# A change to a kernel

A Trainium2 kernel in raw Bass. Each change is traced through the code before it is run; then its result is given, and at the end why.

## The inputs

From the reference program:

~~~python
D_MODEL = 2048
BATCH = 1
SEQ = 256
DEPTH = 1
GRID_W = 64
CTX_LEN = 256
RWKV_HEADS = 16
RWKV_HEAD_DIM = 64
RWKV_WIDTH = RWKV_HEADS * RWKV_HEAD_DIM
DECAY_LORA = 96
ICL_LORA = 96
GATE_LORA = 64
RWKV_GN_EPS = 64e-5
GLA_HEADS = 4
GLA_KEY_DIM = 128
GLA_VAL_DIM = 256
GLA_QK_WIDTH = GLA_HEADS * GLA_KEY_DIM
GLA_V_WIDTH = GLA_HEADS * GLA_VAL_DIM
GLA_GATE_LORA = 16
GLA_TAU = 16.0
GLA_CHUNK = 64
GLA_NORM_EPS = 1e-5
D_FF_RAW = -(-8 * D_MODEL // 3)
D_FF = -(-D_FF_RAW // 256) * 256
NORM_EPS = 1e-6
RWKV_SPLITS = (RWKV_WIDTH, RWKV_WIDTH, RWKV_WIDTH, DECAY_LORA, DECAY_LORA, ICL_LORA, ICL_LORA, GATE_LORA)
GLA_SPLITS = (GLA_QK_WIDTH, GLA_QK_WIDTH, GLA_V_WIDTH, GLA_V_WIDTH, GLA_GATE_LORA, GLA_GATE_LORA)
RWKV_IN = sum(RWKV_SPLITS)
MIX_IN = RWKV_IN + sum(GLA_SPLITS)
N_IN = MIX_IN + 2 * D_MODEL
kernel_name = 'hybrid_rwkv7_gla_gated_dit_block'
~~~

The reference program's inputs, by name, type and shape:

~~~text
x: float32 [1, 256, 2048]
c: float32 [1, 2048]
ctx: float32 [1, 256, 2048]
c_ctx: float32 [2048]
ada_w: float32 [1, 2048, 12288]
ada_b: float32 [1, 12288]
norm_pre_mix: float32 [1, 2048]
norm_post_mix: float32 [1, 2048]
norm_pre_ffn: float32 [1, 2048]
norm_post_ffn: float32 [1, 2048]
w_in: float32 [1, 2048, 10720]
shift_mu: float32 [1, 3520]
rwkv_w0: float32 [1, 2, 1024]
rwkv_w2: float32 [1, 2, 96, 1024]
rwkv_a0: float32 [1, 2, 1024]
rwkv_a2: float32 [1, 2, 96, 1024]
rwkv_g2: float32 [1, 64, 1024]
rwkv_k_k: float32 [1, 1024]
rwkv_k_a: float32 [1, 1024]
rwkv_r_k: float32 [1, 16, 64]
rwkv_ln_g: float32 [1, 1024]
rwkv_ln_b: float32 [1, 1024]
w_rwkv_up: float32 [1, 1024, 2048]
gla_alpha_up: float32 [1, 2, 16, 512]
gla_alpha_b: float32 [1, 2, 512]
gla_norm_g: float32 [1, 1024]
w_gla_up: float32 [1, 1024, 2048]
w_out: float32 [1, 2048, 2048]
ffn_w_gate: float32 [1, 2048, 5632]
ffn_w_up: float32 [1, 2048, 5632]
ffn_w_down: float32 [1, 5632, 2048]
~~~

## The kernel

This version passes the check below. Parts that the changes do not touch are left out, as marked.

~~~python
import math
from contextlib import ExitStack
import concourse.bass as bass
from concourse import mybir
D = 2048
SEQ = 256
CTX = 256
GRID_W = 64
GRID_H = SEQ // GRID_W
RH, RD = 16, 64
RW = RH * RD
LORA = 96
GLORA = 64
GH, GK, GV = 4, 128, 256
GQW, GVW = GH * GK, GH * GV
GLR = 16
FF = 5632
P = 128
KT = D // P
TOK = CTX + SEQ
RWKV_IN = 3 * RW + 4 * LORA + GLORA
MIX_IN = RWKV_IN + 2 * GQW + 2 * GVW + 2 * GLR
PAIRS = RW // P
C = 64
NCH = TOK // C
# ... lines 26 to 63 left out
def hybrid_block(nc, A, out):
# ... lines 65 to 87 left out
    shared_d = dram("rwkv_kk_v_scratch", (P, 2 * PAIRS, TOK))
    r_d = dram("rwkv_r_scratch", (P, PAIRS, SEQ))
    dir_d = dram("rwkv_dir_scratch", (2, P, 3 * PAIRS, TOK))
# ... lines 91 to 93 left out
    def alloc(stack, name, shape, dt=f32):
        return stack.enter_context(nc.sbuf_tensor(name, shape, dt))
# ... lines 96 to 98 left out
    with top:
# ... lines 100 to 110 left out
        class Raw:
# ... lines 112 to 118 left out
            def close(self):
# ... lines 120 to 184 left out
        def bodies(eng, n, body, peel):
            first = 1 if peel else 0
# ... lines 187 to 226 left out
def phase_inputs(nc, A, env):
    alloc, psum, sem, col = (env[k] for k in ("alloc", "psum", "sem", "col"))
# ... lines 229 to 248 left out
        q, at = COL[name], 0
# ... lines 250 to 282 left out
    with ExitStack() as st:
        prow = alloc(st, "prow", [P, PROWS, P])
        xt = alloc(st, "xt", [P, 2, D])
# ... lines 286 to 304 left out
        tokens = [(xt[:, 0], A["ctx"][0, 0:P, :]), (xt[:, 1], A["ctx"][0, P:2 * P, :]),
# ... lines 306 to 494 left out
def phase_w_in(nc, A, env):
    alloc, psum, sem, Ring = (env[k] for k in ("alloc", "psum", "sem", "Ring"))
# ... lines 497 to 506 left out
    with ExitStack() as st:
        ring = Ring(st, "p", env["raw"], LATE * P // 512 * 4)
        stage = alloc(st, "stage", [P, 2, 2, TOK])
# ... lines 510 to 686 left out
        alloc, sem = env["alloc"], env["sem"]
# ... lines 688 to 725 left out
class Gates:
# ... lines 727 to 729 left out
        nc, alloc = env["nc"], env["alloc"]
# ... lines 731 to 735 left out
        alloc, sem = env["alloc"], env["sem"]
        self.first, self.tiles, self.banks = first, tiles, banks
        self.stage = alloc(st, f"{tag}_gate_stage", [P, self.STAGES, SEQ])
# ... lines 739 to 742 left out
    def close(self):
# ... lines 744 to 747 left out
        at = MIX_IN + P * (self.first + t)
        eng.dma_start(self.raw[:, t % 2].rearrange("p (k n) -> p k n", k=KT), self.w[:, :, at:at + P])\
           .then_inc(self.landed[t % 2], 16)
    def multiply(self, pe, at, count):
        for m in range(at, at + count):
            t, k = m // KT, m % KT
            nb = len(self.banks)
            if k == 0:
                if t >= nb:
                    pe.wait_ge(self.copied, t - nb + 1)
                pe.wait_ge(self.landed[t % 2], 16 * ((self.first + t) // 2 + 1))
# ... lines 759 to 762 left out
    def copy(self, act, t):
# ... lines 764 to 767 left out
        act.activation(self.stage[:, s], self.banks[t % len(self.banks)][:, 0:SEQ], ACT.Copy).then_inc(self.copied, 1)
# ... lines 769 to 775 left out
def phase_rwkv_pre(nc, A, out, env):
    alloc, psum, sem, col, px = (env[k] for k in ("alloc", "psum", "sem", "col", "px"))
    shared_d, r_d, dir_d, post_d = (env[k] for k in ("shared_d", "r_d", "dir_d", "post_d"))
# ... lines 779 to 795 left out
    s_lw, s_u, s_nak, s_kd, s_ks = (sem(f"r_{n}") for n in
# ... lines 797 to 802 left out
    with ExitStack() as st:
# ... lines 804 to 816 left out
        kmix = alloc(st, "kmix", [P, 2, TOK])
# ... lines 818 to 820 left out
        sh = alloc(st, "sh", [P, 3, 2, TOK])
        rr = alloc(st, "rr", [P, 3, SEQ])
        sg = alloc(st, "sg", [P, 2, 2, 2, TOK])
        dr = alloc(st, "dr", [P, 2, 2, 3, TOK])
        u = alloc(st, "u", [P, 2, 2, TOK])
        ks = alloc(st, "ks", [P, 2, SEQ])
# ... lines 827 to 833 left out
        lead, per = 32, (KT * gates.tiles - 32) // PAIRS
        def finished(j):
            return [t for t in range(gates.tiles) if lead + per * j < KT * (t + 1) <= lead + per * (j + 1)]
        with nc.Block() as block:
            @block.sync
            def _(sp):
# ... lines 840 to 845 left out
                def load(j):
# ... lines 847 to 853 left out
                    sp.dma_start(rpad[:, j % 2, 1:SEQ + 1], px[T_R + j, :, CTX:]).then_inc(s_in[j % 2], 16)
                def store(j):
# ... lines 856 to 862 stand in the diff
                    sp.wait_ge(s_kd, 2 * (j + 1))
                    sp.wait_ge(s_lw, 2 * (j + 1))
                    for d in range(2):
                        sp.dma_start(dir_d[d].rearrange("p (a j) t -> p a j t", a=3)[:, :, j, :], dr[:, b, d])\
# ... lines 867 to 875 left out
                for j in range(PAIRS):
                    if j + 2 < PAIRS:
# ... lines 878 to 883 left out
                for b in range(2):
                    sp.wait_ge(s_st[b], 16 * N_ST * PAIRS // 2)
                for n in range(3):
                    sp.wait_ge(s_sh[n], 32 * ((PAIRS + 2 - n) // 3))
            @block.gpsimd
            def _(pool):
# ... lines 890 to 905 left out
                for j in range(PAIRS):
# ... lines 907 to 909 left out
                    for d in range(2):
# ... lines 911 to 914 left out
                        if j >= 2:
                            pool.wait_ge(s_kd, 2 * (j - 1))
# ... lines 917 to 921 left out
            def _(act):
                act.wait_ge(s_lx, 80)
                for n in range(5):
                    act.activation(lmid[:, n], lpad[:, n, :, 1:SEQ + 1], ACT.Copy,
                                   scale=one_minus_mu[0:LORA, 24 + n:25 + n]).then_inc(s_mid, 1)
# ... lines 927 to 931 left out
                def middle(j):
# ... lines 933 to 936 left out
                    for n, m in enumerate((PAIRS + j, 2 * PAIRS + j)):
                        act.activation(mid[:, b, n], pad[:, b, n, :, 1:SEQ + 1], ACT.Copy,
                                       scale=one_minus_mu[:, m:m + 1])
                    act.activation(rmid[:, b, :], rpad[:, b, 1:SEQ + 1], ACT.Copy, scale=one_minus_mu[:, j:j + 1])\
                       .then_inc(s_mk, 1)
                def gate(j):
# ... lines 943 to 945 left out
                    act.activation(post[:, j % 2, 1, :], pgate, ACT.Copy).then_inc(s_post, 1)
                middle(0)
                middle(1)
                for j in range(PAIRS):
# ... lines 950 to 960 left out
                    for d in range(2):
                        for w, name in enumerate(("rwkv_w0", "rwkv_a0")):
                            act.wait_ge(s_z, 4 * j + 2 * d + w + 1)
                            act.activation(sg[:, b, w, d, :], pz[2 * w + d][:], ACT.Sigmoid,
                                           bias=col(name, d * PAIRS + j)).then_inc(s_sg, 1)
# ... lines 966 to 973 left out
            def _(pe):
# ... lines 975 to 977 left out
                for j in range(PAIRS):
# ... lines 979 to 996 left out
                    pe.matmul(pgate[:, 0:SEQ], g2[:, at], lx[0:GLORA, 4, CTX:], start=True, stop=True).then_inc(s_bp, 1)
            @block.vector
            def _(dve):
# ... lines 1000 to 1011 left out
                def mix(j):
# ... lines 1013 to 1027 left out
                    dve.tensor_scalar(kx[:, b, :], kmix[:, b, :], col("rwkv_k_k", j), None, ALU.mult).then_inc(s_kx, 1)
                mix(0)
                for j in range(PAIRS):
                    b, b3 = j % 2, j % 3
                    if j + 1 < PAIRS:
                        mix(j + 1)
                    dve.wait_ge(s_ss, j + 1)
                    dve.tensor_scalar(nrm[:, b, :], pss[:], 1e-24, None, ALU.max).then_inc(s_mx, 1)
                    if j >= 2:
# ... lines 1037 to 1048 stand in the diff
                    dve.wait_ge(s_nrm, j + 1)
                    dve.reciprocal(nrm[:, b, :], nrm[:, b, :]).then_inc(s_inv, 1)
                    dve.wait_ge(s_inv, j + 1)
# ... lines 1052 to 1058 stand in the diff
def phase_rwkv_scan(nc, A, out, env, y_sum, yb, raw):
    alloc, psum, sem = (env[k] for k in ("alloc", "psum", "sem"))
    shared_d, r_d, dir_d, yb_d = (env[k] for k in ("shared_d", "r_d", "dir_d", "yb_d"))
    U8 = PAIRS
    GROW = 5
    names = {}
    def sm(name, d):
        if (name, d) not in names:
            names[name, d] = sem(f"s_{name}_{'fb'[d]}")
# ... lines 1068 to 1081 stand in the diff
        q12 = pair_of("q12", [U8, 2, C])
        first = pair_of("first", [U8, C])
        grown = pair_of("grown", [U8, C])
        turned = pair_of("turned", [U8, C])
# ... lines 1086 to 1099 stand in the diff
        refs = alloc(st, "refs", [P, 2])
        pa = [psum(st, f"pa{d}", 2 * U8 * C) for d in range(2)]
        pb = [psum(st, f"pb{d}", 2 * U8 * C) for d in range(2)]
        BANK = 512
        gates = env["gates"].begin(st, env, "s", 2 * KT - Gates.SCAN, Gates.SCAN,
                                   [pb[1][:, n * BANK:(n + 1) * BANK] for n in range(2)])
        STRICT, INCL, LOWER, LEVEL = range(4)
        HEAD = [slice(0, C), slice(C, P)]
        def flat(t):
            return t[:].rearrange("p u c -> p (u c)")
        def quads(t):
            return t.rearrange("p (b u) c -> p b u c", b=2)
        def by_parity(t):
            return t.rearrange("p (u b) c -> p b u c", b=2)
        def over_units(t):
            return t.unsqueeze(1).unsqueeze(1).broadcast_to([P, 2, U8 // 2, C])
        def mask(n, d):
            return over_units(masks[:, d, n, :])
# ... lines 1118 to 1125 stand in the diff
        def by_feature(p, j, h, part=0):
            at = (j % 2) * BANK + part * (BANK // 2) + (j // 2) * C
            return p[HEAD[h], at:at + C]
# ... lines 1129 to 1137 stand in the diff
            return (pb if l % 2 else pa)[d]
        LAST = NCH - 1
        HALVES = [(c, d) for c in range(NCH) for d in range(2)]
        def latent(c):
            return c >= CTX // C
        def first_latent(c):
            return c == CTX // C
        def adds(c):
            return c >= NCH - 2
        def at_token(c, d):
            return (c - 4) * C if d == 0 else (LAST - c) * C
        def run(step):
            def go(name, at, *which):
                if at and name in step:
                    step[name](*at, *which)
            go("prepare", HALVES[0])
            go("forward", HALVES[0])
            for n in range(len(HALVES) + 2):
                d = n % 2
                now = HALVES[n] if n < len(HALVES) else None
                last = HALVES[n - 2] if n >= 2 else None
                lev = HALVES[n - 1] if 1 <= n <= len(HALVES) else None
# ... lines 1160 to 1172 left out
                if early:
                    go("prepare", ahead)
                    go("forward", ahead)
                go("output", last)
                go("prepare3", now)
                go("state", last)
                go("grow", lev, 3)
                go("stage", lev, 4)
                go("scores1", now)
                go("scores2", now)
                go("grow", lev, 4)
                go("scores3", now)
                go("close", lev)
                go("ends", now)
                go("open", now)
                go("own_part", lev)
# ... lines 1189 to 1209 stand in the diff
                        sp.dma_start(masks[:], A["scan_masks"]).then_inc(sm("masks", 0), 16)
                    if c == 2 and d == 0:
# ... lines 1212 to 1215 left out
                    if latent(c):
                        if not first_latent(c):
                            sp.wait_ge(sm("q2", d), c - 4)
# ... lines 1219 to 1222 left out
            def _(dve):
                dve.memset(keep[:], 1.0).then_inc(sm("init", 0), 1)
                dve.wait_ge(sm("init", 0), 1)
                dve.memset(keep[:].rearrange("p (u c) -> p u c", u=U8)[:, :, 0:1], 0.0).then_inc(sm("init", 0), 1)
                for n, v in ((0, REF), (1, -REF)):
# ... lines 1228 to 1240 stand in the diff
                    dve.wait_ge(sm("in", d), c * 16 + 16)
# ... lines 1242 to 1252 stand in the diff
                    dve.wait_ge(sm("e2", d), c + 1)
                    if c:
                        dve.wait_ge(sm("rhs", d), c)
                    dve.tensor_tensor(q12[d][:, :, 0, :], kkv[d][:, 0], decays(d, 1), ALU.mult).then_inc(sm("q1", d), 1)
                def prepare3(c, d):
                    if not latent(c):
# ... lines 1259 to 1262 left out
                    dve.tensor_tensor(q12[d][:, :, 1, :], rc[d][:], decays(d, 0), ALU.mult).then_inc(sm("q2", d), 1)
                def turn(c, d, l, src):
                    dve.transpose(turned[d][:], src).then_inc(sm("turned", d), 1)
                    dve.wait_ge(sm("turned", d), c * GROW + (l + 1))
                    dve.tensor_tensor(quads(step[d][:]), quads(turned[d][:]), mask(LEVEL + l, d), ALU.mult)\
                       .then_inc(sm("step", d), 1)
                def stage(c, d, l):
                    dve.wait_ge(sm("step", d), c * GROW + l)
                    dve.wait_ge(sm("level", d), c * GROW + l)
                    turn(c, d, l, narrow(level(d, l - 1)))
                def scores1(c, d):
                    if c:
                        dve.wait_ge(sm("level", d), c * GROW)
                    else:
                        dve.wait_ge(sm("masks", 0), 16)
                    dve.wait_ge(sm("n", d), c + 1)
# ... lines 1279 to 1294 stand in the diff
                    if c:
                        dve.wait_ge(sm("k", d), c)
# ... lines 1297 to 1300 left out
                def open_(c, d):
                    dve.wait_ge(sm("first", d), c + 1)
# ... lines 1303 to 1322 stand in the diff
                    yat = y_sum[:, :, at_token(c, d):at_token(c, d) + C]
                    dve.wait_ge(sm("y", d), c - 3)
# ... lines 1325 to 1334 stand in the diff
                        act.wait_ge(sm("s12", d), c)
                    act.activation(es[d][:], b[d][:], ACT.Exp, bias=refs[:, 1:2], scale=-1.0).then_inc(sm("es", d), 1)
                def forward(c, d):
                    act.wait_ge(sm("b", d), c + 1)
                    if c:
                        act.wait_ge(sm("q1", d), c)
                    if latent(c) and not first_latent(c):
                        act.wait_ge(sm("q2", d), c - 4)
                    act.activation(decays(d, 0), b[d][:], ACT.Exp, bias=refs[:, 0:1]).then_inc(sm("e2", d), 1)
                def ends(c, d):
                    last = 0 if d else C - 1
                    if c:
                        act.wait_ge(sm("S", d), c)
                    act.activation(e_end[d][:].unsqueeze(2), b[d][:, :, last:last + 1], ACT.Exp).then_inc(sm("e_end", d), 1)
                    if (c, d) == (0, 0):
                        gates.copy(act, 0)
                def output(c, d):
                    if not latent(c) or adds(c):
                        return
                    act.wait_ge(sm("y", d), c - 3)
                    yat = y_sum[:, :, at_token(c, d):at_token(c, d) + C]
# ... lines 1356 to 1368 stand in the diff
                    if (c, d, l) == (0, 0, 4):
                        gates.copy(act, 1)
                def close(c, d):
                    act.wait_ge(sm("level", d), c * GROW + GROW)
                    act.activation(quads(grown[d][:]), narrow(level(d, GROW - 1)), ACT.Copy).then_inc(sm("grown", d), 1)
                def rhs_copy(c, d):
                    act.wait_ge(sm("rhs", d), c + 1)
# ... lines 1376 to 1384 stand in the diff
                    pool.memset(t[:], 0.0).then_inc(sm("cleared", 0), 1)
                pool.wait_ge(sm("gla_in", 0), 16)
                pool.tensor_copy(yb[:, 0], g[:]).then_inc(sm("gla_hi", 0), 1)
                pool.wait_ge(sm("gla_hi", 0), 1)
                pool.tensor_tensor(yb[:, 1], g[:], b32(yb[:, 0]), ALU.subtract).then_inc(sm("gla_lo", 0), 1)
                pool.wait_ge(sm("gla_lo", 0), 1)
# ... lines 1391 to 1397 stand in the diff
                def feat(t, j, h):
# ... lines 1399 to 1406 stand in the diff
                    return tok if l % 2 else odd_last
                def scores1(c, d):
                    if (c, d) == (0, 1):
                        pe.wait_ge(gates.copied, Gates.SCAN)
                    pe.wait_ge(sm("q1", d), c + 1)
                    pe.wait_ge(sm("s12", d), c + 1)
                    if c:
                        pe.wait_ge(sm("rhsc", d), c)
                    if latent(c) and not first_latent(c):
                        if adds(c - 1):
                            pe.wait_ge(sm("ysum", d), 1)
# ... lines 1418 to 1460 stand in the diff
                    pe.wait_ge(sm("step", d), c * GROW + (l + 1))
# ... lines 1462 to 1470 stand in the diff
                                         start=True, stop=True)
                    last.then_inc(sm("level", d), 1)
                def inverse(c, d):
# ... lines 1474 to 1488 stand in the diff
                        pe.wait_ge(sm("S", d), c)
                    pe.wait_ge(sm("own", d), c + 1)
                    for j, h in UNITS:
                        last = pe.matmul(by_token(pb[d], j, h), feat(q12[d][:, :, 0, :], j, h), feat(S[d], j, h), start=False, stop=True, skip_group_check=True)
# ... lines 1493 to 1501 stand in the diff
                        return
                    pe.wait_ge(sm("rhsc", d), c + 1)
                    for j, h in UNITS:
                        last = pe.matmul(by_feature(pb[d], j, h), feat(S[d], j, h), feat(q12[d][:, :, 1, :], j, h), start=j < 2, stop=False, skip_group_check=True)
                    last.then_inc(sm("from_state", d), 1)
# ... lines 1507 to 1534 stand in the diff
def phase_gla(nc, A, out, env):
    alloc, psum, sem, col, px = (env[k] for k in ("alloc", "psum", "sem", "col", "px"))
    ident, ones, yb_d = (env[k] for k in ("ident", "ones", "yb_d"))
    BT = SEQ // P
# ... lines 1539 to 1556 left out
    with ExitStack() as st:
# ... lines 1558 to 1567 left out
        vt = alloc(st, "g_vt", [P, 2 * BT, GVW])
# ... lines 1569 to 1574 left out
        S = [alloc(st, f"g_S{d}", [P, GH, GV]) for d in range(2)]
# ... lines 1576 to 1581 left out
        one = alloc(st, "one", [P, 1])
# ... lines 1583 to 1589 left out
        with nc.Block() as block:
            @block.sync
            def _(sp):
# ... lines 1593 to 1602 left out
                sp.dma_start(qr[:], rows(T_GQ, GH, CTX)).then_inc(s_q, 16)
                sp.dma_start(gm[:], A["gla_masks"]).then_inc(s_mask, 16)
                sp.dma_start(gr[:], rows(T_GG, VT, CTX)).then_inc(s_g, 16)
# ... lines 1606 to 1620 left out
            def _(pool):
                pool.wait_ge(s_k, 16)
                pool.tensor_copy(k[:].rearrange("p f (c r) -> p f c r", r=GRID_H), colmajor(kr[:, :, CTX:])).then_inc(s_kp, 1)
                pool.wait_ge(s_v, 16)
                pool.tensor_copy(vp[:].rearrange("p f (c r) -> p f c r", r=GRID_H), colmajor(vr[:, :, CTX:])).then_inc(s_vp, 1)
# ... lines 1626 to 1631 left out
            def _(act):
# ... lines 1633 to 1641 left out
                for d in range(2):
# ... lines 1643 to 1647 left out
                    act.activation(ez[:], ez[:], ACT.Exp, scale=-1.0).then_inc(s_exp, 1)
# ... lines 1649 to 1653 left out
                for f in range(GH):
                    act.activation(q[:, f].rearrange("p (c r) -> p c r", r=GRID_H),
                                   qr[:, f].rearrange("p (r c) -> p c r", c=GRID_W), ACT.Copy, scale=float(GK) ** -0.5)
                    act.activation(q_twice[:, f].rearrange("p (c r) -> p c r", r=GRID_H),
                                   qr[:, f].rearrange("p (r c) -> p c r", c=GRID_W), ACT.Copy,
                                   scale=2 * float(GK) ** -0.5).then_inc(s_qp, 1)
                for n in range(2 * VT * BT // 4):
                    act.wait_ge(s_vt, n + 1)
                    blk, f = n // 2, 4 * (n % 2)
                    act.activation(vt[:, blk, f * P:(f + 4) * P], pl[n % 4][:], ACT.Copy).then_inc(s_vtc, 1)
                for d in range(2):
                    act.wait_ge(s_be, d + 1)
                    act.activation(kc[:], kc[:], ACT.Exp, scale=1 / GLA_TAU).then_inc(s_bx, 1)
                    act.activation(qb[d][:], B[d][:, :, CTX:], ACT.Exp, scale=1 / GLA_TAU).then_inc(s_qb, 1)
# ... lines 1668 to 1677 left out
                for n, (l, d) in enumerate(ORDER):
# ... lines 1679 to 1682 left out
                    act.activation(E[:, n % 2], E[:, n % 2], ACT.Exp, scale=1 / GLA_TAU).then_inc(s_e, 1)
                    if l == LEVELS - 1:
                        act.wait_ge(s_att, n + 1)
                        src, dst = (0, 1) if d == 0 else (1, 0)
                        act.activation(att[:, :, src, dst, :], pl[2 * (n % 2)][:].rearrange("p (h t) -> p h t", h=GH),
                                       ACT.Copy).then_inc(s_sel2, 1)
# ... lines 1689 to 1703 left out
            def _(dve):
# ... lines 1705 to 1720 left out
                for d in range(2):
# ... lines 1722 to 1727 left out
                    rev = slice(None, None, -1 if d else 1)
                    dve.tensor_tensor_scan(out=B[d][:].rearrange("p h t -> p (h t)")[:, rev],
                                           data0=keep[:].rearrange("p h t -> p (h t)"),
                                           data1=zb[d][:].rearrange("p h t -> p (h t)")[:, rev], initial=0.0,
# ... lines 1732 to 1903 left out
def phase_mix(nc, A, out, env, y, ya, yb, m, h2, hid, slots, raw, place):
# ... lines 1905 to 1938 left out
    row = place("o_gain_row", 64, [P, D])
# ... lines 1940 to 1945 left out
    stage = place("f_stage", 130, [P, 2, SEQ])
# ... lines 1947 to 1965 left out
    with ExitStack() as st:
# ... lines 1967 to 1982 left out
        with nc.Block() as block:
# ... lines 1984 to 2032 left out
            def _(act):
# ... lines 2034 to 2041 left out
                def affine(c):
                    act.wait_ge(s_gn, c + 1)
                    for f in range(2 * c, 2 * c + 2):
                        act.activation(y[:, f, :], y[:, f, :], ACT.Identity, bias=col("rwkv_ln_b", f),
                                       scale=col("rwkv_ln_g", f)).then_inc(s_aff, 1)
# ... lines 2047 to 2126 left out
                def body(i):
                    for g in range(2):
                        first = isinstance(i, int) and i == 0 and g == 0
# ... lines 2130 to 2165 left out
            def _(dve):
# ... lines 2167 to 2310 left out
                def body(i):
                    for g in range(2):
                        first = isinstance(i, int) and i == 0 and g == 0
# ... lines 2314 to 2486 left out
    alloc, end_phase = env["alloc"], env["end_phase"]
# ... lines 2488 to 2539 left out
def kernel(**inputs):
# ... lines 2541 to 2545 left out
    for name in _INS:
        a = np.ascontiguousarray(inputs[name])
        arrays[f"in_{name}"] = a
        A[name] = nc.dram_tensor(f"in_{name}", a.shape, mybir.dt.from_np(a.dtype), kind="ExternalInput").ap()
    for name, a in consts().items():
        arrays[name] = a
        A[name] = nc.dram_tensor(name, a.shape, f32, kind="ExternalInput").ap()
# ... lines 2553 to 2556 left out
~~~

## The check

Each version is built for the chip and then run in the instruction-level simulator with its race detector on. The run must end, and the outputs must be finite and agree with the reference within bounds. A version can fail by a data race, a semaphore race, a deadlock, NaN or inf, wrong values, a read of memory that it has not written, or a refusal by the build. The simulator fills memory that was never written with NaN and refuses most reads of bytes that still belong to an earlier tile.

## Change 1, to the kernel above

~~~diff
--- before.py
+++ after.py
@@ -856,7 +856,8 @@
                     b = j % 2
                     sp.wait_ge(s_kk, j + 1)
                     sp.wait_ge(s_mix, 3 * (j + 1))
-                    sp.dma_start(shared_d.rearrange("p (a j) t -> p a j t", a=2)[:, :, j, :], sh[:, j % 3])\
+                    apart = PAIRS + 1 - 2 * b
+                    sp.dma_start(shared_d[:, j:j + apart + 1:apart, :], sh[:, j % 3])\
                       .then_inc(s_sh[j % 3], 16)
                     sp.dma_start(r_d[:, j, :], rr[:, j % 3, :]).then_inc(s_sh[j % 3], 16)
                     sp.wait_ge(s_nak, 2 * (j + 1))
@@ -1037,12 +1038,12 @@
                         dve.wait_ge(s_st[b], 16 * N_ST * (j // 2))
                     for d in range(2):
                         dve.wait_ge(s_u, 2 * j + d + 1)
-                        dve.tensor_tensor(dr[:, b, d, 2, :], u[:, b, d, :], kmix[:, b, :], ALU.mult).then_inc(s_kd, 1)
+                        dve.tensor_tensor(dr[:, b, d, 2 - b, :], u[:, b, d, :], kmix[:, b, :], ALU.mult).then_inc(s_kd, 1)
                     dve.wait_ge(s_kd, 2 * (j + 1))
                     dve.wait_ge(s_mix, 3 * (j + 1))
                     if j >= 2:
                         dve.wait_ge(s_bp, j - 1)
-                    dve.tensor_tensor(ks[:, b, :], dr[:, b, 0, 2, CTX:], dr[:, b, 1, 2, CTX:], ALU.add).then_inc(s_ks, 1)
+                    dve.tensor_tensor(ks[:, b, :], dr[:, b, 0, 2 - b, CTX:], dr[:, b, 1, 2 - b, CTX:], ALU.add).then_inc(s_ks, 1)
                     dve.wait_ge(s_ks, j + 1)
                     dve.scalar_tensor_tensor(out=ks[:, b, :], in0=ks[:, b, :], scalar=col("rwkv_r_k", j),
                                              in1=rr[:, b3, :], op0=ALU.mult, op1=ALU.mult).then_inc(s_rk, 1)
@@ -1052,7 +1053,7 @@
                     dve.tensor_tensor(sh[:, b3, 0, :], kx[:, b, :], nrm[:, b, :], ALU.mult).then_inc(s_kk, 1)
                     dve.wait_ge(s_kk, j + 1)
                     for d in range(2):
-                        dve.scalar_tensor_tensor(out=dr[:, b, d, 1, :], in0=sg[:, b, 1, d, :], scalar=-1.0,
+                        dve.scalar_tensor_tensor(out=dr[:, b, d, 1 + b, :], in0=sg[:, b, 1, d, :], scalar=-1.0,
                                                  in1=sh[:, b3, 0, :], op0=ALU.mult, op1=ALU.mult).then_inc(s_nak, 1)
                     dve.wait_ge(s_bp, j + 1)
                     dve.tensor_tensor(post[:, b, 0, :], pbonus[:, 0:SEQ], sh[:, b3, 1, CTX:], ALU.mult).then_inc(s_post, 1)
@@ -1068,14 +1069,16 @@
         return names[name, d]
     with ExitStack() as st:
         masks = alloc(st, "masks", [P, 2, 3 + GROW, C])
-        half_eye = alloc(st, "half_eye", [P, U8, C])
+        eye_r = alloc(st, "eye_r", [P, P], f32r)
+        eyes_r = alloc(st, "eyes_r", [P, U8 // 2, C], f32r)
         g = alloc(st, "b_gla", [P, U8, SEQ])
         eye = env["ident"]
         def pair_of(name, shape, dt=f32):
             return [alloc(st, f"{name}_{x}", [P] + shape, dt) for x in "fb"]
         kkv = pair_of("kkv", [2, U8, C])
         rc = pair_of("rc", [U8, C])
-        ldr = pair_of("ldr", [3, U8, C])
+        ld = pair_of("ld", [U8, C])
+        s12 = pair_of("s12", [U8, 2, C])
         b = pair_of("b", [U8, C])
         e2 = pair_of("e2", [U8, C + 1])
         es = pair_of("es", [U8, C])
@@ -1086,14 +1089,11 @@
         step = pair_of("step", [U8, C])
         cross = pair_of("cross", [U8, C])
         xt = pair_of("xt", [U8, C])
-        t2r2 = pair_of("t2r2", [U8, 2, C])
-        t2, r2 = [[t[:, :, n, :] for t in t2r2] for n in range(2)]
-        r1 = pair_of("r1", [U8, C])
+        t2 = pair_of("t2", [U8, C])
+        r12 = pair_of("r12", [2 * U8, C])
         rhs = pair_of("rhs", [U8, C])
-        vt = pair_of("vt", [U8, C])
-        s1t = pair_of("s1t", [U8, C])
-        s2t = pair_of("s2t", [U8, C])
-        u = pair_of("u", [U8, C])
+        st12 = pair_of("st12", [2 * U8, C])
+        uv = pair_of("uv", [2 * U8, C])
         S = pair_of("S", [U8, C])
         e_end = pair_of("e_end", [U8])
         keep = alloc(st, "keep", [P, U8 * C])
@@ -1118,8 +1118,10 @@
         def narrow(p, part=0):
             at = part * (BANK // 2)
             return p[:].rearrange("p (b x) -> p b x", b=2)[:, :, at:at + BANK // 2].rearrange("p b (u c) -> p b u c", c=C)
-        def paired(p):
-            return p[:].rearrange("p (u q c) -> p u q c", q=2, c=C)
+        def whole(p):
+            return p[:].rearrange("p (n c) -> p n c", c=C)
+        def own_blocks(t, b):
+            return t[:, U8 * b:U8 * b + U8, :].rearrange("p (u h) c -> p h u c", h=2)
         def decays(d, before):
             at = 1 - before if d == 0 else before
             return e2[d][:, :, at:at + C]
@@ -1129,9 +1131,13 @@
         def by_token(p, j, h, part=0):
             at = h * BANK + part * (BANK // 2) + (j // 2) * C
             return p[HEAD[j % 2], at:at + C]
-        def by_token_pair(p, j, h, n):
-            at = h * BANK + (j // 2) * 2 * C
-            return p[HEAD[j % 2], at:at + n * C]
+        def by_other(p, j, h):
+            at = h * BANK + (j // 2) * C
+            return p[HEAD[1 - j % 2], at:at + C]
+        def block_of(j, h):
+            return U8 * (j % 2) + j // 2 * 2 + h
+        def by_block(p, j, h):
+            return p[:, block_of(j, h) * C:block_of(j, h) * C + C]
         def placed(l):
             return by_token if l % 2 else by_feature
         def level(d, l):
@@ -1189,21 +1195,24 @@
                 go("tokens", now)
                 go("flips", now)
                 go("inverse", lev)
-                go("flips2", now)
+                go("halve", lev)
                 if not early:
                     go("prepare", ahead)
                     go("forward", ahead)
-                go("halve", lev)
         with nc.Block() as block:
             @block.sync
             def _(sp):
                 for c, d in HALVES:
                     at = c * C if d == 0 else (LAST + 4 - c if latent(c) else LAST - 4 - c) * C
                     if c:
-                        for n in ("q1", "b", "s2tr"):
+                        sp.wait_ge(sm("b", d), c)
+                    sp.dma_start(ld[d][:], dir_d[d, :, 0:U8, at:at + C]).then_inc(sm("in", d), 16)
+                    if c:
+                        for n in ("q1", "strn"):
                             sp.wait_ge(sm(n, d), c)
-                    sp.dma_start(ldr[d][:].rearrange("p a u t -> p (a u) t"), dir_d[d, :, :, at:at + C])\
-                      .then_inc(sm("in", d), 16)
+                    for n in range(2):
+                        sp.dma_start(s12[d][:, :, n, :], dir_d[d, :, U8 + U8 * n:2 * U8 + U8 * n, at:at + C])\
+                          .then_inc(sm("in_s12", d), 16)
                     sp.dma_start(kkv[d][:].rearrange("p a u t -> p (a u) t"), shared_d[:, :, at:at + C])\
                       .then_inc(sm("in_kkv", d), 16)
                     if c == 0 and d == 0:
@@ -1228,13 +1237,14 @@
                     dve.memset(refs[:, n:n + 1], v).then_inc(sm("init", 0), 1)
                 for h in range(2):
                     own = eye[HEAD[h], HEAD[h]]
-                    dve.tensor_scalar(half_eye[HEAD[h]], own.unsqueeze(1).broadcast_to([C, U8, C]), 0.5, None, ALU.mult).then_inc(sm("init", 0), 1)
+                    dve.tensor_copy(eyes_r[HEAD[h]], own.unsqueeze(1).broadcast_to([C, U8 // 2, C])).then_inc(sm("init", 0), 1)
                     for t in cross + first:
                         dve.tensor_copy(t[HEAD[h]], own.unsqueeze(1).broadcast_to([C, U8, C])).then_inc(sm("init", 0), 1)
+                dve.tensor_copy(eye_r[:], eye[:]).then_inc(sm("init", 0), 1)
                 for d in range(2):
                     edge = C if d else 0
                     dve.memset(e2[d][:, :, edge:edge + 1], math.exp(REF)).then_inc(sm("init", 0), 1)
-                dve.wait_ge(sm("init", 0), 16)
+                dve.wait_ge(sm("init", 0), 17)
                 dve.wait_ge(sm("cleared", 0), 2)
                 def prepare(c, d):
                     rev = slice(None, None, -1 if d else 1)
@@ -1242,11 +1252,12 @@
                     if c:
                         dve.wait_ge(sm("e_end", d), c)
                     dve.tensor_tensor_scan(out=flat(b[d])[:, rev], data0=keep[:],
-                                           data1=ldr[d][:, 0].rearrange("p u c -> p (u c)")[:, rev], initial=0.0,
+                                           data1=flat(ld[d])[:, rev], initial=0.0,
                                            op0=ALU.mult, op1=ALU.add).then_inc(sm("b", d), 1)
                 def prepare1(c, d):
+                    dve.wait_ge(sm("in_s12", d), c * 32 + 32)
                     dve.wait_ge(sm("es", d), c + 1)
-                    dve.tensor_tensor(ldr[d][:, 1:3], ldr[d][:, 1:3], es[d][:].unsqueeze(1).broadcast_to([P, 2, U8, C]),
+                    dve.tensor_tensor(s12[d][:], s12[d][:], es[d][:].unsqueeze(2).broadcast_to([P, U8, 2, C]),
                                       ALU.mult).then_inc(sm("s12", d), 1)
                 def prepare2(c, d):
                     dve.wait_ge(sm("in_kkv", d), c * 16 + 16)
@@ -1279,16 +1290,13 @@
                     dve.copy_predicated(quads(first[d][:]), mask(LOWER, d).bitcast(mybir.dt.uint32), narrow(pb[d]))\
                        .then_inc(sm("first", d), 1)
                 def scores2(c, d):
-                    n = 2 if latent(c) else 1
-                    dve.wait_ge(sm("t2r2", d), c + 1)
-                    dve.tensor_tensor(t2r2[d][:, :, 0:n, :], paired(pa[d])[:, :, 0:n, :],
-                                      masks[:, d, STRICT:STRICT + n, :].unsqueeze(1).broadcast_to([P, U8, n, C]), ALU.mult)\
-                       .then_inc(sm("t2", d), 1)
+                    dve.wait_ge(sm("t2s", d), c + 1)
+                    dve.tensor_tensor(quads(t2[d][:]), narrow(pa[d]), mask(STRICT, d), ALU.mult).then_inc(sm("t2", d), 1)
                 def scores3(c, d):
                     if latent(c):
-                        dve.wait_ge(sm("r1s", d), c - 3)
-                        dve.tensor_tensor(quads(r1[d][:]), narrow(pb[d]), mask(INCL, d), ALU.mult)\
-                           .then_inc(sm("r1", d), 1)
+                        dve.wait_ge(sm("r12s", d), c - 3)
+                        dve.tensor_tensor(r12[d][:], whole(pb[d]), masks[:, d, INCL, :].unsqueeze(1)
+                                          .broadcast_to([P, 2 * U8, C]), ALU.mult).then_inc(sm("r12", d), 1)
                 def close(c, d):
                     low, high = (32, 0) if d else (0, 32)
                     dve.wait_ge(sm("grown", d), c * GROW + GROW)
@@ -1303,20 +1311,13 @@
                     if c:
                         dve.wait_ge(sm("step", d), c * GROW)
                     turn(c, d, 0, first[d][:])
-                def halve(c, d):
-                    dve.wait_ge(sm("k", d), c + 1)
-                    dve.scalar_tensor_tensor(out=quads(xt[d][:]), in0=narrow(pa[d]), scalar=0.5,
-                                             in1=quads(half_eye[:]), op0=ALU.mult, op1=ALU.add)\
-                       .then_inc(sm("inverse", d), 1)
                 def state(c, d):
                     if c == LAST:
                         return
                     dve.wait_ge(sm("st", d), c + 1)
-                    dve.tensor_tensor(by_parity(S[d][:]), by_parity(S[d][:]), narrow(pa[d], 1), ALU.add).then_inc(sm("sadd", d), 1)
-                    dve.wait_ge(sm("sadd", d), c + 1)
                     dve.wait_ge(sm("e_end", d), c + 1)
-                    dve.tensor_tensor(S[d][:], S[d][:], e_end[d][:].unsqueeze(2).broadcast_to([P, U8, C]), ALU.mult)\
-                       .then_inc(sm("S", d), 1)
+                    dve.tensor_tensor(by_parity(S[d][:]), narrow(pa[d], 1), e_end[d][:].rearrange("p (u b) -> p b u", b=2)
+                                      .unsqueeze(3).broadcast_to([P, 2, U8 // 2, C]), ALU.mult).then_inc(sm("S", d), 1)
                 def output(c, d):
                     if not adds(c):
                         return
@@ -1325,10 +1326,10 @@
                     dve.wait_ge(sm("ycopy", 1 - d), 2)
                     dve.tensor_tensor(by_parity(yat), by_parity(yat), narrow(pb[d]), ALU.add).then_inc(sm("ysum", d), 1)
                 run(dict(prepare=prepare, prepare1=prepare1, prepare2=prepare2, prepare3=prepare3, stage=stage, scores1=scores1, scores2=scores2, scores3=scores3,
-                         close=close, open=open_, halve=halve, state=state, output=output))
+                         close=close, open=open_, state=state, output=output))
             @block.scalar
             def _(act):
-                act.wait_ge(sm("init", 0), 16)
+                act.wait_ge(sm("init", 0), 17)
                 def prepare(c, d):
                     act.wait_ge(sm("b", d), c + 1)
                     if c:
@@ -1356,13 +1357,15 @@
                     act.activation(by_parity(yat), narrow(pb[d]), ACT.Copy).then_inc(sm("ycopy", d), 1)
                 def tokens(c, d):
                     act.wait_ge(sm("vtr", d), c + 1)
-                    act.activation(quads(vt[d][:]), narrow(pb[d]), ACT.Copy).then_inc(sm("vt", d), 1)
+                    for b in range(2):
+                        act.activation(uv[d][HEAD[1 - b], U8 * b:U8 * b + U8, :],
+                                       whole(pb[d])[HEAD[1 - b], 0:U8, :], ACT.Copy).then_inc(sm("vt", d), 1)
                 def flips(c, d):
-                    act.wait_ge(sm("s1tr", d), c + 1)
-                    act.activation(quads(s1t[d][:]), narrow(pa[d]), ACT.Copy).then_inc(sm("s1t", d), 1)
-                def flips2(c, d):
-                    act.wait_ge(sm("s2tr", d), c + 1)
-                    act.activation(quads(s2t[d][:]), narrow(pb[d]), ACT.Copy).then_inc(sm("s2t", d), 1)
+                    act.wait_ge(sm("strn", d), c + 1)
+                    act.activation(st12[d][:], whole(pa[d]), ACT.Copy).then_inc(sm("st12", d), 1)
+                def halve(c, d):
+                    act.wait_ge(sm("k", d), c + 1)
+                    act.activation(quads(xt[d][:]), narrow(pa[d]), ACT.Copy, scale=0.5).then_inc(sm("inverse", d), 1)
                 def stage(c, d, l):
                     act.wait_ge(sm("turned", d), c * GROW + (l + 1))
                     act.activation(quads(grown[d][:]), narrow(level(d, l - 1)), ACT.Copy).then_inc(sm("grown", d), 1)
@@ -1376,9 +1379,10 @@
                     act.activation(quads(rhs[d][:]), narrow(pb[d]), ACT.Copy).then_inc(sm("rhsc", d), 1)
                 def u_step(c, d):
                     act.wait_ge(sm("u", d), c + 1)
-                    act.activation(quads(u[d][:]), narrow(pa[d]), ACT.Copy).then_inc(sm("uc", d), 1)
+                    for b in range(2):
+                        act.activation(own_blocks(uv[d], b)[HEAD[b]], narrow(pa[d])[HEAD[b]], ACT.Copy).then_inc(sm("uc", d), 1)
                 run(dict(prepare=prepare, forward=forward, ends=ends, output=output,
-                         tokens=tokens, flips=flips, flips2=flips2, stage=stage, close=close, rhs=rhs_copy, u=u_step))
+                         tokens=tokens, flips=flips, halve=halve, stage=stage, close=close, rhs=rhs_copy, u=u_step))
             @block.gpsimd
             def _(pool):
                 for t in S:
@@ -1391,7 +1395,7 @@
             @block.tensor
             def _(pe):
                 gates.multiply(pe, 0, KT)
-                pe.wait_ge(sm("init", 0), 16)
+                pe.wait_ge(sm("init", 0), 17)
                 pe.wait_ge(sm("cleared", 0), 2)
                 FOURS = [[(j, 0), (j + 1, 1), (j, 1), (j + 1, 0)] for j in range(0, U8, 2)]
                 UNITS = [unit for four in FOURS for unit in four]
@@ -1399,8 +1403,10 @@
                     return t[HEAD[h], j, :]
                 def tok(t, j, h):
                     return t[HEAD[j % 2], U8 // 2 * h + j // 2, :]
-                def flip(t, j, h):
-                    return t[HEAD[j % 2], j // 2 * 2 + h, :]
+                def other(t, j, h):
+                    return t[HEAD[1 - j % 2], U8 // 2 * h + j // 2, :]
+                def source(t, j, h, n):
+                    return t[HEAD[h], j, (n + j) % 2, :]
                 def odd_last(t, j, h):
                     return t[HEAD[h], U8 // 2 * (j % 2) + j // 2, :]
                 def held(l):
@@ -1418,43 +1424,38 @@
                         else:
                             pe.wait_ge(sm("ycopy", d), c - 4)
                     for j, h in UNITS:
-                        last = pe.matmul(by_token(pb[d], j, h), feat(q12[d][:, :, 0, :], j, h), feat(ldr[d][:, 1], j, h),
+                        last = pe.matmul(by_token(pb[d], j, h), feat(q12[d][:, :, 0, :], j, h), source(s12[d], j, h, 0),
                                          start=True, stop=True)
                     last.then_inc(sm("n", d), 1)
                 def scores2(c, d):
-                    n = 2 if latent(c) else 1
                     if c:
-                        pe.wait_ge(sm("sadd", d), c)
-                    if latent(c):
-                        pe.wait_ge(sm("q2", d), c - 3)
+                        pe.wait_ge(sm("S", d), c)
                     for j, h in UNITS:
-                        last = pe.matmul(by_token_pair(pa[d], j, h, n), feat(ldr[d][:, 2], j, h),
-                                         q12[d][HEAD[h], j, 0:n, :].rearrange("p q c -> p (q c)"), start=True, stop=True)
-                    last.then_inc(sm("t2r2", d), 1)
+                        last = pe.matmul(by_other(pa[d], j, h), source(s12[d], j, h, 1), feat(q12[d][:, :, 0, :], j, h),
+                                         start=True, stop=True)
+                    last.then_inc(sm("t2s", d), 1)
                 def scores3(c, d):
-                    if latent(c):
-                        pe.wait_ge(sm("first", d), c + 1)
-                        for j, h in UNITS:
-                            last = pe.matmul(by_token(pb[d], j, h), feat(ldr[d][:, 1], j, h), feat(q12[d][:, :, 1, :], j, h),
-                                             start=True, stop=True)
-                        last.then_inc(sm("r1s", d), 1)
-                def turn_all(p, t, d):
-                    for j in range(0, U8, 2):
-                        at = (j // 4) * BANK + (j // 2 % 2) * P
-                        last = pe.transpose(p[d][:, at:at + P], t[:, j:j + 2, :].rearrange("p u c -> p (u c)"), eye[:])
-                    return last
+                    pe.wait_ge(sm("first", d), c + 1)
+                    if not latent(c):
+                        return
+                    pe.wait_ge(sm("q2", d), c - 3)
+                    for j, h in UNITS:
+                        last = pe.matmul(by_block(pb[d], j, h), s12[d][HEAD[h], j].rearrange("p a c -> p (a c)"),
+                                         feat(q12[d][:, :, 1, :], j, h), start=True, stop=True)
+                    last.then_inc(sm("r12s", d), 1)
                 def tokens(c, d):
                     pe.wait_ge(sm("in_kkv", d), c * 16 + 16)
-                    pe.wait_ge(sm("first", d), c + 1)
                     if latent(c):
-                        pe.wait_ge(sm("r1", d), c - 3)
-                    turn_all(pb, kkv[d][:, 1], d).then_inc(sm("vtr", d), 1)
+                        pe.wait_ge(sm("r12", d), c - 3)
+                    for i in range(U8 // 2):
+                        last = pe.transpose(pb[d][:, i * P:(i + 1) * P],
+                                            kkv[d][:, 1, 2 * i:2 * i + 2].rearrange("p u c -> p (u c)"), eye[:])
+                    last.then_inc(sm("vtr", d), 1)
                 def flips(c, d):
                     pe.wait_ge(sm("t2", d), c + 1)
-                    turn_all(pa, ldr[d][:, 1], d).then_inc(sm("s1tr", d), 1)
-                def flips2(c, d):
-                    pe.wait_ge(sm("vt", d), c + 1)
-                    turn_all(pb, ldr[d][:, 2], d).then_inc(sm("s2tr", d), 1)
+                    for j in range(U8):
+                        last = pe.transpose(pa[d][:, j * P:(j + 1) * P], s12[d][:, j].rearrange("p a c -> p (a c)"), eye[:])
+                    last.then_inc(sm("strn", d), 1)
                 def grow(c, d, l):
                     if (c, d) == (0, 0) and l < 4:
                         gates.multiply(pe, KT + 4 * l, 4)
@@ -1462,9 +1463,9 @@
                     if l:
                         pe.wait_ge(sm("grown", d), c * GROW + l)
                     if l == 0:
-                        pe.wait_ge(sm("s1t", d), c + 1)
+                        pe.wait_ge(sm("st12", d), c + 1)
                     if l == 1:
-                        pe.wait_ge(sm("s2t", d), c + 1)
+                        pe.wait_ge(sm("vt", d), 2 * c + 2)
                     src, of = (grown, held(l - 1)) if l else (first, tok)
                     for j, h in UNITS:
                         last = pe.matmul(placed(l)(level(d, l), j, h), of(step[d], j, h), of(src[d], j, h),
@@ -1474,15 +1475,19 @@
                     pe.wait_ge(sm("grown", d), c * GROW + GROW)
                     pe.wait_ge(sm("cross", d), c * 2 + 2)
                     of = held(GROW - 1)
+                    for b in range(2):
+                        pe.matmul(pa[d][:, b * BANK:b * BANK + BANK // 2], eye_r[:],
+                                  eyes_r[:].rearrange("p u c -> p (u c)"), start=True, stop=False, skip_group_check=True)
                     for j, h in UNITS:
                         last = pe.matmul(placed(GROW)(pa[d], j, h), of(grown[d], j, h), of(cross[d], j, h),
-                                         start=True, stop=True)
+                                         start=False, stop=True, skip_group_check=True)
                     last.then_inc(sm("k", d), 1)
                 def own_part(c, d):
                     pe.wait_ge(sm("t2", d), c + 1)
-                    pe.wait_ge(sm("vt", d), c + 1)
+                    pe.wait_ge(sm("vt", d), 2 * c + 2)
                     for j, h in UNITS:
-                        last = pe.matmul(by_token(pb[d], j, h), tok(t2[d], j, h), flip(vt[d], j, h), start=j < 2, stop=False, skip_group_check=True)
+                        last = pe.matmul(by_token(pb[d], j, h), other(t2[d], j, h), uv[d][HEAD[1 - j % 2], block_of(j, h), :],
+                                         start=j < 2, stop=False, skip_group_check=True)
                     last.then_inc(sm("own", d), 1)
                 def rhs_sum(c, d):
                     if c:
@@ -1493,9 +1498,17 @@
                     last.then_inc(sm("rhs", d), 1)
                 def u_step(c, d):
                     pe.wait_ge(sm("inverse", d), c + 1)
+                    goes_on = c != LAST
+                    if goes_on:
+                        for b in range(2):
+                            at = b * BANK + BANK // 2
+                            pe.matmul(pa[d][:, at:at + BANK // 2], eye[:],
+                                      S[d][:].rearrange("p (u b) c -> p b u c", b=2)[:, b], start=True, stop=False,
+                                      skip_group_check=True)
                     pe.wait_ge(sm("rhsc", d), c + 1)
                     for j, h in UNITS:
-                        last = pe.matmul(by_token(pa[d], j, h), tok(xt[d], j, h), tok(rhs[d], j, h), start=True, stop=True)
+                        last = pe.matmul(by_token(pa[d], j, h), tok(xt[d], j, h), tok(rhs[d], j, h), start=not goes_on,
+                                         stop=True, skip_group_check=True)
                     last.then_inc(sm("u", d), 1)
                 def from_state(c, d):
                     if not latent(c):
@@ -1507,28 +1520,24 @@
                 def output(c, d):
                     if not latent(c):
                         return
-                    pe.wait_ge(sm("r1", d), c - 3)
-                    pe.wait_ge(sm("t2", d), c + 1)
+                    pe.wait_ge(sm("r12", d), c - 3)
                     pe.wait_ge(sm("from_state", d), c - 3)
+                    pe.wait_ge(sm("uc", d), 2 * c + 2)
                     for j, h in UNITS:
-                        pe.matmul(by_feature(pb[d], j, h), flip(vt[d], j, h), tok(r2[d], j, h), start=False, stop=False, skip_group_check=True)
-                    pe.wait_ge(sm("uc", d), c + 1)
-                    for j, h in UNITS:
-                        last = pe.matmul(by_feature(pb[d], j, h), tok(u[d], j, h), tok(r1[d], j, h), start=False, stop=True, skip_group_check=True)
+                        at = block_of(j, h)
+                        last = pe.matmul(by_feature(pb[d], j, h), uv[d][:, at, :], r12[d][:, at, :], start=False, stop=True,
+                                         skip_group_check=True)
                     last.then_inc(sm("y", d), 1)
                 def state(c, d):
                     if c == LAST:
                         return
-                    pe.wait_ge(sm("uc", d), c + 1)
-                    pe.wait_ge(sm("s1t", d), c + 1)
-                    pe.wait_ge(sm("s2t", d), c + 1)
-                    for four in FOURS:
-                        for j, h in four:
-                            pe.matmul(by_feature(pa[d], j, h, 1), flip(s2t[d], j, h), flip(vt[d], j, h), start=True, stop=False)
-                        for j, h in four:
-                            last = pe.matmul(by_feature(pa[d], j, h, 1), flip(s1t[d], j, h), tok(u[d], j, h), start=False, stop=True)
+                    pe.wait_ge(sm("st12", d), c + 1)
+                    pe.wait_ge(sm("uc", d), 2 * c + 2)
+                    for j, h in UNITS:
+                        last = pe.matmul(by_feature(pa[d], j, h, 1), st12[d][:, 2 * j + h, :], uv[d][:, block_of(j, h), :],
+                                         start=False, stop=True, skip_group_check=True)
                     last.then_inc(sm("st", d), 1)
-                run(dict(scores1=scores1, scores2=scores2, tokens=tokens, flips=flips, flips2=flips2, scores3=scores3,
+                run(dict(scores1=scores1, scores2=scores2, tokens=tokens, flips=flips, scores3=scores3,
                          grow=grow, inverse=inverse, own_part=own_part, rhs=rhs_sum, u=u_step,
                          from_state=from_state, state=state, output=output))
 GLA_COPY = {4: 6, 8: 8, 13: 10}
~~~

### Trace

1. The hunks in order.
   - Pre phase: strided `shared_d` store; `dr` slots 1 and 2 trade places for odd j.
   - Buffers: `ldr` becomes `ld`+`s12`; `t2r2`, `r1`, `vt`, `u`, `s1t`, `s2t` become `t2`, `r12`, `uv`, `st12`; `half_eye` becomes `eye_r`, `eyes_r`.
   - Helpers: `whole`, `own_blocks`, `by_other`, `block_of`, `by_block`.
   - `run`: `flips2` goes; `halve` moves to ACT, before the late prepare.
   - SP: `in_s12`, `strn`. DVE: init 17, prepare1, scores2, scores3, state. ACT: tokens, flips, halve, u_step.
   - PE: every scan step on `pa`/`pb` but `rhs_sum` and `from_state`, with identity matmuls in `inverse` and `u_step`.

2. Does the slice name two rows? `apart = PAIRS + 1 - 2 * b`: j=0 gives 0:10:9, rows 0 and 9; j=3 gives 3:11:7, rows 3 and 10; j=7 gives 7:15:7, rows 7 and 14. Thus kk of j stays at j and v lands at 8+(j xor 1), each row once.

3. `dr`: even j has nak in 1 and kd in 2; odd j has kd in `2 - b`=1 and nak in `1 + b`=2. The `ks` add reads `2 - b`, the slot just written. The store follows waits on `s_nak`, `s_kd` and `s_lw`, and `s_st` guards reuse of all slots.

4. `s12[:, j, n]` receives `dir_d` row 8+8n+j. `source` picks `(n + j) % 2`: n=0 gives slot 0 for even j and 1 for odd j, nak both times; n=1 gives kd. Prepare1 multiplies both slots by `es` broadcast over axis 2, shape [P,8,2,64].

5. DMA reuse. `ld` is read only by the scan, and `b>=c` guards it. `s12` is last read by flips, after scores1-3 in PE order; `strn>=c` guards it. `kkv` is read by prepare2 (`q1>=c`) and by PE tokens, ahead of flips. `in_s12` gets 32 per chunk, waited at 32, 64, ..., 256; the next pair is issued only after `strn`, so no foreign increment fills the count. Could SP block? Half m needs `strn` of half m-2, run two iterations earlier, so no cycle.

6. Init count: keep 2, refs 2, two halves of 1+4 = 10, `eye_r` 1, edges 2, which makes 17. All three waits say 17.

7. scores2 writes `by_other`: partitions of 1-j%2, bank h, column (j//2)*64. `narrow` to `quads(t2)` keeps h and j//2, and `other` reads the same partitions. Previous contents of `pa` are released by `S>=c`: DVE wrote S after reading part 1, and `st` followed PE's wait on `uc`.

8. scores3: `by_block` for (0,0) is columns 0-63, for (7,1) block 15, columns 960-1023, inside two banks. M=128 puts slot 0 rows in the lower half and slot 1 in the upper. INCL masks both, as it did for r1 and for r2 (STRICT+1). `first` and `q2` are waited for.

9. Question: does scores3 let two row tiles write one bank and quadrant together? (0,0) uses row tile 0, bank 0; (0,1) uses row tile 1, bank 0, all quadrants. The Trainium skill (PSUM) says different row tiles must not write one bank at the same time. The issue order is (0,0), (1,1), (0,1), (1,0). (0,1) reuses the rows of (1,1), and the TensorE page states that matmuls start and end in program order, so (1,1) ending implies (0,0) ended. (1,0) against (1,1) is separated by (0,1), and (2,0) follows (1,0) on its own rows. The argument rests on same-row matmuls not overlapping, so a residue of doubt stays.

10. Tokens: four transposes fill `pb` bank 0, block 2i+h. The swapped v rows put v(2i+1) on partitions 0-63 and v(2i) on 64-127. For b=0 ACT copies the upper half to blocks 0-7, for b=1 the lower half to blocks 8-15; `block_of` agrees. `own_blocks` drops u at U8*b+2u+h on `HEAD[b]`. Hence even units hold u over v, odd units v over u, matching the halves of `r12`.

11. Flips: `st12` block 2j+h has slot 0 tokens below and slot 1 above: nak over kd for even j, the reverse for odd j. It pairs with `uv`. `grow` 0 waits for `st12` before rewriting `pa`; `grow` 1 waits `vt` at 2c+2 before rewriting `pb`.

12. Reuse of `uv`, `r12`, `st12`, `t2`: their readers for c-1 precede, in PE order, the matmuls whose semaphores (`vtr`, `r12s`, `strn`, `t2s`) release the new writes. The u half follows `u>=c+1`. Two increments per chunk on `vt` and `uc` are met by 2c+2: 2 at c=0, 10 at c=4, 16 at c=7.

13. Inverse: `eye_r.T @ eyes_r` puts the 64-wide identity in every block of part 0, both banks. The units then use start=False; bits are set, so they add. ACT scales by 0.5, giving 0.5I+0.5X as before. The waits on `grown` and `cross` free `pa` first. Both operands are f32r, written by `tensor_copy` into f32r.

14. Do the bits serve `u_step`? Identity times S into part 1 with start=True clears each bank on all quadrants, per the Trainium skill's PSUM page. Part 0 units with start=False therefore overwrite, giving u. Part 1 bits are set, so `state` adds. At c=7 start is True and `state` is skipped on PE and DVE. Between `u_step` and `state` for one d, only the other direction's `pa` is written. S is ready: `rhs_sum` needed `S>=c`, and at c=0 `cleared` 2.

15. DVE state: `S = pa * e_end` equals (S+sum)*e_end. Unit 2u+b reads bank b, column u, with `e_end` rearranged alike. `output` starts False on bits that `from_state` set with j<2 in each bank and half.

16. ACT halve waits on `k` after flips(now). PE reaches inverse(lev) needing `grown` from ACT close(lev) and `cross` from DVE close(lev), both issued earlier. No cycle. Xt's earlier reader, `u_step(c-1)`, precedes that inverse on PE.

17. Space per partition: removed 2048+12288+8192+4096+16384 = 43008 bytes; added 512+1024+4096+8192+4096+8192+8192+8192 = 42496. It shrinks. Left-out scan lines could name a removed semaphore; nothing printed does.

18. Layouts, counts and accumulate bits agree. The riskiest new access is `by_block` in scores3, held apart by the order in `FOURS`; next is part 0 of `u_step`, closed by the two start=True identity matmuls. The forecast is that the version will pass.

Verdict before the run: it passes the check (chance of passing: 77 in 100).

### Result

The version failed with a data race.

~~~text
PsumBankConflict: PSUM bank conflict (core 0): PE WRITE(pb0) and the earlier PE WRITE(pb0) both use PSUM bank 4, partitions 0-31, and nothing orders them: the earlier instruction is PE instruction #4844 and engine PE is only synchronized with PE instructions through #4811. PSUM collision: two Tensor Engine matmuls from different row tiles (stationary operands at SBUF partitions 0 and 64, tiling mode 64x128) write the same PSUM bank quadrant (partitions 0-127 and 0-127) without ordering. The PE array runs different row tiles of one tiling mode concurrently; on trn2 this is NRT error 1004 (PSUM_COLLISION) at 4 or more fp32 columns per matmul and silently wrong sums at 1-2 columns.
Prior Instruction I-9334 :  PE Matmult wait:S[s_q2_f]>=1 out=[dt.float32@pb0_set:[[1024, 128], [1, 64]]] in=[dt.float32@q12_f_set+64:[[1024, 64], [1, 64]], dt.float32@s12_f_set:[[1024, 64], [1, 128]]] start_tensor_calc=True stop_tensor_calc=True tile_size=(64, 128) tile_position=(0, 0) 
Current Instruction I-9336 :  PE Matmult out=[dt.float32@pb0_set+64:[[1024, 128], [1, 64]]] in=[dt.float32@q12_f_set+65600:[[1024, 64], [1, 64]], dt.float32@s12_f_set+65536:[[1024, 64], [1, 128]]] start_tensor_calc=True stop_tensor_calc=True tile_size=(64, 128) tile_position=(64, 0) 
~~~

## Trying a fix

Step 9 found this pair: I-9334 is unit (0,0) on row tile 0, I-9336 is (0,1) on row tile 64, `pb0` columns 0 and 64 of bank 4. Program order alone does not separate them; the bank must follow the row tile, h.

~~~diff
--- before.py
+++ after.py
@@ -1138,5 +1138,5 @@
             return U8 * (j % 2) + j // 2 * 2 + h
         def by_block(p, j, h):
-            return p[:, block_of(j, h) * C:block_of(j, h) * C + C]
+            return p[:, (U8 * h + j) * C:(U8 * h + j + 1) * C]
         def placed(l):
             return by_token if l % 2 else by_feature
@@ -1526,5 +1526,5 @@
                     for j, h in UNITS:
                         at = block_of(j, h)
-                        last = pe.matmul(by_feature(pb[d], j, h), uv[d][:, at, :], r12[d][:, at, :], start=False, stop=True,
+                        last = pe.matmul(by_feature(pb[d], j, h), uv[d][:, at, :], r12[d][:, U8 * h + j, :], start=False, stop=True,
                                          skip_group_check=True)
                     last.then_inc(sm("y", d), 1)
~~~

Block `U8 * h + j` names all 16 blocks once and keeps row tile 0 in the first bank, row tile 64 in the second. The masked copy keeps block order, with one mask for all, so `output` finds r12 at the new index while `uv` keeps `block_of`. No count or size changes. The remaining risk is a second fault in the accumulation after this point, since the run stopped in the first latent chunk. Chance of passing: 86 in 100.

The patched version passed the check.

The run confirms the cure within the check; the patched version was not run on a chip. Only the block order that scores3 leaves in `pb` and `r12`, and the index by which `output` reads `r12`, changed, with no added wait and no part of the change given up. "The bank must follow the row tile" is too strong: a completion wait between units of different row tiles that share a bank would also do. The printed lines show no other such place.

## Why change 1 failed

The deciding rule is in the Trainium skill's PSUM page: two row tiles of one tiling mode must not write one bank and quadrant unsynchronized. Before the change, scores3 wrote through `by_token`, whose bank is h, the same h that picks the row tile; scores2 did so through `by_token_pair`. Each bank therefore had one row tile.

The PSUM page measured error 1004 at 4 or more columns; these matmuls have 64. Chip harm is therefore likely, though this exact spacing, with (1,1) between, is not run.

The trace in hindsight. Step 9 found the pair, the shared bank 0 and all quadrants, then closed it with "so (1,1) ending implies (0,0) ended". That implication is sound, but it needs (0,1) to start only after (1,1) has ended. The step assumed this from "(0,1) reuses the rows of (1,1)". The TensorE page says the drain of one matmul overlaps the fill of the next, and gives ordered starts and ends, not start after end. The PSUM page leaves the synchronization of row tiles to software, and scores3 has no wait inside its loop. The same assumption makes step 9's other two separations unfounded: (0,1) issued between (1,1) and (1,0) does not keep those two apart in bank 1, and (1,0) issued between (0,1) and (2,0) does not keep those two apart in bank 0.

A comparison in the printed code would have shown the change. In `scores1`, `scores2` and `rhs_sum` the operands start at `HEAD[h]`, and `by_token` and `by_other` choose the bank by h, hence by row tile there; `by_feature` separates h by partition half in `from_state`. Only `by_block` gave one bank both row tiles with 128-partition outputs.

Step 18 repeated the error in calling that access "held apart by the order in `FOURS`". The patched version leaves that order as it was and moves only the blocks.

To carry over. When a change widens a K=64 matmul's output to 128 partitions or moves its columns, tabulate row tile, bank and quadrants per unit. Two row tiles of one tiling mode in one bank and quadrant need real synchronization; a matmul issued between them on the same rows does not supply it.
